# A change to a kernel

A Trainium2 kernel in raw Bass. Each change is traced through the code before it is run; then its result is given, and at the end why.

## The inputs

From the reference program:

~~~python
D_MODEL = 1024
BATCH = 1
SEQ = 256
DEPTH = 2
CHUNK = 64
N_META = 16
N_PAD = CHUNK - N_META
N_MIXERS = 2
RMS_EPS = 1e-6
L2_EPS = 1e-6
GDN_QK_HEADS = 8
GDN_V_HEADS = 16
GDN_HEAD_DIM = 128
GDN_CONV = 4
GDN_KEY_DIM = GDN_QK_HEADS * GDN_HEAD_DIM
GDN_VAL_DIM = GDN_V_HEADS * GDN_HEAD_DIM
GDN_QKV_DIM = 2 * GDN_KEY_DIM + GDN_VAL_DIM
GDN_IN = GDN_QKV_DIM + GDN_VAL_DIM + 2 * GDN_V_HEADS
ML_HEADS = 4
ML_QK_DIM = 128
ML_V_DIM = 256
ML_GATE_CAP = 15.0
ML_QK_TOT = ML_HEADS * ML_QK_DIM
ML_V_TOT = ML_HEADS * ML_V_DIM
ML_IN = 2 * ML_QK_TOT + 2 * ML_V_TOT + 2 * ML_HEADS
FFN_DIM = 2816
FFN_CONV = 3
N_GDN_LAYERS = (DEPTH + 1) // 2
N_ML_LAYERS = DEPTH // 2
CONV_WIDTH = 512
CONV_K = 3
SWA_HEADS = 8
SWA_KV_HEADS = 2
SWA_HEAD_DIM = 64
WINDOW = 128
SWA_BLOCK = 128
GLA_HEADS = 4
GLA_DK = 64
GLA_DV = 128
GLA_GATE_RANK = 16
GLA_GATE_TAU = 16.0
GLA_CHUNK = 64
MLA_HEADS = 4
MLA_Q_RANK = 256
MLA_KV_RANK = 128
MLA_NOPE = 64
MLA_ROPE = 32
MLA_V = 128
MLA_BLOCK = 128
def setup_inputs(seed=0):
    out = dict(first_inputs(seed))
    for name, value in second_inputs(seed + 1).items():
        if name != "x":
            out[name + "_2"] = value
    return out
def setup_inputs(seed=0):
    import zlib
    import numpy as np
    out = dict(_drawn_inputs(seed))
    spreads = {}
    factors = {'ev_sinks_2': 8.0,
     'od_gla_w_gate_2': 3.784,
     'od_gla_b_gate_2': 8.0,
     'od_gla_norm_g_2': 8.0,
     'od_mla_q_norm_g_2': 8.0,
     'od_mla_kv_norm_g_2': 8.0}
    for name, (base, spread) in spreads.items():
        noise = np.random.default_rng([zlib.crc32(name.encode()), seed]).standard_normal(out[name].shape)
        drawn = base * np.exp(spread * noise) if base else spread * noise
        out[name] = __import__('jax').numpy.asarray(drawn.astype(out[name].dtype))
    for name, factor in factors.items():
        out[name] = (out[name] * factor).astype(out[name].dtype)
    return out
~~~

## The kernel

This version passes the check below. Parts that the changes do not touch are left out, as marked.

~~~python
from contextlib import ExitStack
import numpy as np
import concourse.bass as bass
from concourse import mybir
from concourse.alu_op_type import AluOpType as ALU
F32 = mybir.dt.float32
F32R = mybir.dt.float32r
ACT = mybir.ActivationFunctionType
AX = mybir.AxisListType.X
P = 128
D = 1024
KC = D // P
N_META, SEQ = 16, 256
T1 = N_META + SEQ
T2 = SEQ
# ... lines 16 to 18 left out
GK, GV, GD = 8, 16, 128
CHUNKS = ((0, T1 % P), (T1 % P, P), (T1 % P + P, P))
NCH, HEAD_T = len(CHUNKS), T1 % P
LEVELS = [1 << s for s in range(1, HEAD_T.bit_length() - 1)]
NF = NCH - 1
GROWS = 48
# ... lines 25 to 29 left out
FC = FF // P
# ... lines 31 to 33 left out
SLOTS = 4
AHEAD = 3
# ... lines 36 to 42 left out
    def mark(self, name):
        self.seen += 1
        base, turns = self.loop or (0, 1)
        self.table[name] = (base, self.seen, turns)
        return self.sem, 1
    def repeat(self, turns):
        return _Repeat(self, turns)
    def at(self, name, i=None):
        if not self.counted and name not in self.table:
            return self.sem, 1
        base, seen, turns = self.table[name]
        per_turn = self.table.get(("per turn", base), 0)
        if i is None:
            return self.sem, base + (turns - 1) * per_turn + seen
        return self.sem, i * per_turn + (base + seen)
class _Repeat:
    def __init__(self, steps, turns):
        self.steps, self.turns = steps, turns
# ... lines 61 to 91 left out
PHASES = [("gdn_in", "tiles", 48), ("gdn_out", "wide", 16), ("up0", "tiles", 44), ("down0", "wide", 22),
          ("ml_in", "tiles", 25), ("ml_out", "wide", 8), ("up1", "tiles", 44), ("down1", "wide", 22),
          ("ev_in", "tiles", 18), ("ev_out", "wide", 8), ("up2", "tiles", 44), ("down2", "wide", 22),
          ("od_in", "tiles", 17), ("od_out", "wide", 8), ("up3", "tiles", 44), ("down3", "wide", 22)]
FIRST_BLOCK, _n = {}, 0
for _name, _kind, _count in PHASES:
    FIRST_BLOCK[_name] = _n
    _n += _count
NBLOCKS = _n
COUNT = {n: c for n, _, c in PHASES}
# ... lines 102 to 140 left out
def lay_out(a):
# ... lines 142 to 146 left out
    def ffn(gate, up, down):
        both = np.stack([gate.reshape(D, FC, P), up.reshape(D, FC, P)], 2).reshape(D, 2 * f)
        return [tile_blocks(both), wide_blocks(down)]
# ... lines 150 to 158 stand in the diff
    u = a["ffn_w_up"]
    stream += ffn(u[0, :, :f], u[0, :, f:], a["ffn_w_down"][0])
    mlg = np.zeros((D, P), np.float32)
    mlg[:, 0:4], mlg[:, 32:36] = mw[:, 3072:3076], mw[:, 3076:3080]
    stream += [tile_blocks(np.concatenate([mlg, mw[:, :3072]], 1)), wide_blocks(a["ml_w_out"][0])]
# ... lines 164 to 176 left out
    def rows(v):
# ... lines 178 to 182 left out
    for n in range(2):
        cw = np.concatenate([a["ffn_conv_w"][n], a["ffn_conv_b"][n][None]], 0)
        both = np.stack([cw[:, :f].reshape(4, FC, P), cw[:, f:].reshape(4, FC, P)], 2).reshape(4, 2 * f)
        put(f"ffn{n}", per_tile(both))
    put("ev_conv", per_tile(a["ev_conv_w_2"][0]))
# ... lines 188 to 200 left out
    gates = np.concatenate([gw[:, 6160:], gw[:, 6144:6160], gw[:, 6160:]], 1)
# ... lines 202 to 214 left out
def build(nc, stream, params, consts, mla, hs_in, out, table):
# ... lines 216 to 230 left out
    xf, xs = shared("xf", [P, 2 * KC, T1], "xs", [P, 2 * KC, T1])
# ... lines 232 to 240 left out
    big, hf = shared("big", [P, 48, T1], "hf", [P, 48, T1])
    mix = sb("mix", [P, KC, T1])
    cv = sb("cv", [P, 8, T1])
    work = sb("work", [P, WORK])
    bank = [ctx.enter_context(nc.psum_tensor(f"bank{i}", [P, 512], F32)) for i in range(8)]
    def pv(name, k=0, n=1, rows=P):
        lo = AT[name][0] + k
        return par[0:rows, lo:lo + n]
    def cn(name, rows=P, lo=0, cols=None):
        a, b = CAT[name]
        return con[0:rows, a + lo:a + lo + cols if cols else b]
    ones, ident = cn("ones"), cn("ident")
# ... lines 253 to 257 left out
    block_split = sem("block_split")
    block_used = sem("block_used")
    bank_free = sem("bank_free")
# ... lines 261 to 263 left out
    def S(phase, engine):
        key = f"{phase}_{engine}"
        if key not in steps:
            steps[key] = Steps(sem(key), table, key)
        return steps[key]
# ... lines 269 to 282 left out
    def split_hi(act, n, i=0):
        s = n % SLOTS
        act.wait_ge(block_loaded[s], i * (16 * 8 // SLOTS) + 16 * (n // SLOTS + 1))
        if n >= SLOTS:
            act.wait_ge(block_used, i * 8 + (n - SLOTS + 1))
        nc.scalar.activation(whi[:, s, :], raw[:, s, :], ACT.Copy).then_inc(hi_split, 1)
    def split_lo(dve, n, i=0):
        s = n % SLOTS
        dve.wait_ge(hi_split, i * 8 + (n + 1))
        nc.vector.tensor_tensor(wlo[:, s, :], raw[:, s, :], whi[:, s, :].bitcast(F32), ALU.subtract).then_inc(block_split, 1)
    def fourth(phase):
        return FIRST_BLOCK[phase] + AHEAD
    def split_all(engine, split, phase, lo=0, count=None):
        b0 = FIRST_BLOCK[phase] + AHEAD + lo
        n = min(count or COUNT[phase] - lo, NBLOCKS - b0)
        if n >= 16:
            with engine.Fori(0, n // 8) as i:
                for j in range(8):
                    split(engine, b0 + j, i)
        for j in range(n // 8 * 8 if n >= 16 else 0, n):
            split(engine, b0 + j)
    def three(out_, slot, c, hi, lo, start, stop):
        w = slice(c * P, (c + 1) * P)
        nc.tensor.matmul(out_, whi[:, slot, w], hi, start=start, stop=False)
        nc.tensor.matmul(out_, whi[:, slot, w], lo, start=False, stop=False)
        return nc.tensor.matmul(out_, wlo[:, slot, w], hi, start=False, stop=stop)
    def pe_tiles(pe, phase, g0, name, count=None, meanwhile=lambda k: None):
        b0, n = FIRST_BLOCK[phase], count or COUNT[phase]
        T = width(phase)
        mm = nc.tensor.matmul
        for k in range(KC + 1):
            if k < KC:
                w = slice(k * P, (k + 1) * P)
                pe.wait_ge(*S("norm", "act").at(f"{name}_hi{k}"))
                for j in range(AHEAD):
                    o, s = rhs_out(g0 + j, phase), (b0 + j) % SLOTS
                    if k == 0:
                        pe.wait_ge(block_split, b0 + j + 1)
                        pe.wait_ge(bank_free, g0 + j + 1)
                    mm(o, whi[:, s, w], xs[:, k, 0:T], start=(k == 0), stop=False)
                    mm(o, wlo[:, s, w], xs[:, k, 0:T], start=False, stop=False)
            if k:
# ... lines 325 to 327 left out
                for j in range(AHEAD):
                    last = mm(rhs_out(g0 + j, phase), whi[:, (b0 + j) % SLOTS, w], xs[:, KC + k - 1, 0:T], start=False, stop=(k == KC))
                    if k == KC:
                        last.then_inc(block_used, 1)
        def tile(j, i=0):
            g = g0 + j
            pe.wait_ge(block_split, i * 8 + (b0 + j + 1))
            pe.wait_ge(bank_free, i * 8 + (g + 1))
            for k in range(KC):
# ... lines 337 to 345 stand in the diff
        if FIRST_BLOCK[phase] < FIRST_BLOCK["ev_in"]:
            return T1
        return TB if phase in ("up2", "od_in", "up3") else T2
    def rhs_out(g, phase):
        return bank[g % 8][:, 0:width(phase)]
    def wide_done(engine, phase, m):
        if m < 7:
            engine.wait_ge(*S("wide", "pe").at(f"{phase}_m{m}"))
        else:
            engine.wait_ge(block_used, used_after(phase))
    def pe_wide(pe, phase, g0, ready, bank_ready=lambda pe, b: None, meanwhile=lambda m: None):
        b0, n = FIRST_BLOCK[phase], COUNT[phase]
        T = T1 if b0 < FIRST_BLOCK["ev_in"] else T2
        def rows(k, i=None):
            at = k if i is None else i * 8 + k
            lo = n + k if i is None else i * 8 + (n + k)
            pe.wait_ge(block_split, (0 if i is None else i * 8) + (b0 + k + 1))
            ready(pe, k, i)
            for m in range(8):
                if k == 0 and i is None:
                    pe.wait_ge(bank_free, g0 + m + 1)
                    bank_ready(pe, (g0 + m) % 8)
                last = three(rhs_out(g0 + m, phase), (b0 + k) % SLOTS, m, hf[:, at, 0:T], hf[:, lo, 0:T], k == 0, k == n - 1)
                if i is None and k == n - 1 and m < 7:
                    last.then_inc(*S("wide", "pe").mark(f"{phase}_m{m}"))
                    meanwhile(m)
            last.then_inc(block_used, 1)
        if n == 22:
            rows(0)
            with pe.Fori(0, 2) as i:
                for k in range(1, 9):
                    rows(k, i)
            for k in range(17, 22):
                rows(k)
        else:
            for k in range(n):
                rows(k)
# ... lines 383 to 392 left out
        nc.scalar.activation(dst, dst, ACT.Exp, scale=-0.5).then_inc(*S("norm", "act").mark(f"{name}_scale"))
    def pre_pe(pe, name, g):
        pe_sum(pe, name, g, lambda m: sq[:, m, :], T1)
    def pre_act(act, name, g, ready, meanwhile=lambda: None):
# ... lines 397 to 415 left out
    def mix_act(act, name, src, n, ready):
        ready(act)
        for k in range(n):
            nc.scalar.activation(hf[:, k, 0:src(k).shape[1]], src(k), ACT.Copy).then_inc(*S("norm", "act").mark(f"{name}_hi{k}"))
    def mix_dve(dve, name, src, n, ready):
        ready(dve)
        for k in range(n):
            T = src(k).shape[1]
            dve.wait_ge(*S("norm", "act").at(f"{name}_hi{k}"))
            nc.vector.tensor_tensor(hf[:, n + k, 0:T], src(k), hf[:, k, 0:T].bitcast(F32), ALU.subtract
                                    ).then_inc(*S("norm", "dve").mark(f"{name}_lo{k}"))
# ... lines 427 to 533 left out
        for tap in range(1, taps):
# ... lines 535 to 547 left out
    def pairs(engine, pair, steps_=None):
# ... lines 549 to 556 left out
    def ffn_tiles(f, g0, j, i, base):
        t = 2 * j + base
        if f < 2:
            lo = AT[f"ffn{f}"][0]
            W = par[:, lo:lo + 176].rearrange("p (t k) -> p t k", k=4)
# ... lines 562 to 565 left out
    TAIL = 4
    w_bias = head_v[:, 0:8]
    def ffn_act(act, f, g0):
        st, v, b0, c0 = S("ffn", "act"), S("ffn", "dve"), FIRST_BLOCK[f"up{f}"], CONV0[f"up{f}"]
# ... lines 570 to 593 left out
        st, a_, b0 = S("ffn", "dve"), S("ffn", "act"), FIRST_BLOCK[f"up{f}"]
# ... lines 595 to 615 left out
    def ffn_pool(pool, f, g0):
        st, T = S("ffn", "pool"), T1 if f < 2 else T2
        def pair(j, i, base):
# ... lines 619 to 623 left out
            if f < 2:
                pool.wait_ge(*S("ffn", "act").at(f"silu{f}_{base}_{j}", i))
                nc.gpsimd.tensor_tensor(h, cv[:, 2 * j, 0:T], h, ALU.mult).then_inc(*st.mark(f"h{f}_{base}_{j}"))
                pool.wait_ge(*st.at(f"h{f}_{base}_{j}", i))
            else:
                pool.wait_ge(bank_free, ii * 8 + (8 + g0 + base + 2 * j + 2))
            nc.gpsimd.tensor_copy(hi, h).then_inc(*st.mark(f"hi{f}_{base}_{j}"))
            pool.wait_ge(*st.at(f"hi{f}_{base}_{j}", i))
            nc.gpsimd.tensor_tensor(lo, h, hi.bitcast(F32), ALU.subtract).then_inc(conv_taken, 2)
# ... lines 633 to 636 left out
            pe.wait_ge(conv_taken, c if i is None else i * 16 + c)
        return ready
    G, _g = {}, 0
# ... lines 640 to 646 stand in the diff
    def used_after(phase):
        return FIRST_BLOCK[phase] + COUNT[phase]
    at = lambda ap, c: ap[:, CHUNKS[c][0]:CHUNKS[c][0] + CHUNKS[c][1]]
    wk = lambda lo, n: work[:, lo:lo + n]
    flat = lambda ap: ap.rearrange("p a b -> p (a b)")
    over = lambda ap, n: ap.unsqueeze(1).to_broadcast([ap.shape[0], n, ap.shape[1]])
    alone = lambda ap, n: ap.unsqueeze(2).to_broadcast([ap.shape[0], ap.shape[1], n])
# ... lines 654 to 686 left out
    G_tok, bias, el, eG, gt = (tabs[:, NCH * GROWS + n * NCH * GV:NCH * GROWS + (n + 1) * NCH * GV] for n in range(5))
# ... lines 688 to 706 left out
    def gdn_gates_act(act):
        g, a_ = G["gdn_g"], S("gdn", "act")
        A = nc.scalar.activation
        rows = lambda name: pv(name, rows=GROWS)
# ... lines 711 to 716 left out
        A(row_t, row_t, ACT.Exp, scale=-1.0).then_inc(*a_.mark("e"))
        act.wait_ge(*a_.at("e"))
        A(row_t, row_t, ACT.Ln, bias=1.0).then_inc(*a_.mark("softplus"))
# ... lines 720 to 723 left out
        v, a_ = S("gdn", "dve"), S("gdn", "act")
# ... lines 725 to 729 left out
        pl, c0 = S("gdn", "pool"), CONV0["gdn_in"]
# ... lines 731 to 737 left out
        W = par[:, lo:lo + 128].rearrange("p (t k) -> p t k", k=4)
        return [(bank[(G["gdn_in"] + 2 * j + a) % 8], 2 * j + a, W[:, i * 8 + (2 * j + a), :]) for a in range(2)]
    def gdn_in_dve(dve):
        st_, g0, b0 = S("gin", "dve"), G["gdn_in"], FIRST_BLOCK["gdn_in"]
# ... lines 742 to 748 left out
        st_, g0, b0, c0 = S("gin", "act"), G["gdn_in"], FIRST_BLOCK["gdn_in"], CONV0["gdn_in"]
# ... lines 750 to 775 left out
        m, v, a_, pl = S("gdn", "pe"), S("gdn", "dve"), S("gdn", "act"), S("gdn", "pool")
# ... lines 777 to 1068 left out
        m, v, a_, pl = S("gdn", "pe"), S("gdn", "dve"), S("gdn", "act"), S("gdn", "pool")
        A = nc.scalar.activation
# ... lines 1071 to 1079 left out
        A(rk_row, rk_row, ACT.Exp, scale=-0.5).then_inc(*a_.mark("rk"))
# ... lines 1081 to 1244 left out
        m, v, a_, pl = S("gdn", "pe"), S("gdn", "dve"), S("gdn", "act"), S("gdn", "pool")
        tt, ts, stt = nc.vector.tensor_tensor, nc.vector.tensor_scalar, nc.vector.scalar_tensor_tensor
# ... lines 1247 to 1410 left out
        nc.vector.tensor_tensor(hf[:, 16 + k, :], big[:, 32 + k, :], hf[:, k, :].bitcast(F32), ALU.subtract).then_inc(*S("norm", "dve").mark(f"gdn_lo{k}"))
# ... lines 1412 to 1415 left out
        m, v, a_, pl = S("gdn", "pe"), S("gdn", "dve"), S("gdn", "act"), S("gdn", "pool")
        tt = nc.gpsimd.tensor_tensor
# ... lines 1418 to 1464 left out
    vt = work[:, 3640:4408].rearrange("p (b d) -> p b d", b=3)
# ... lines 1466 to 1468 left out
        A = nc.scalar.activation
# ... lines 1470 to 1475 left out
        A(i_row, i_row, ACT.Identity, bias=pv("ml_ib", rows=MH)).then_inc(*s.mark("ib"))
        A(f_row, f_row, ACT.Identity, bias=pv("ml_fb", rows=MH)).then_inc(*s.mark("fb"))
        act.wait_ge(*s.at("fb"))
        A(i_row, i_row, ACT.Tanh, scale=1.0 / GATE_CAP).then_inc(*s.mark("i"))
        A(f_row, f_row, ACT.Tanh, scale=1.0 / GATE_CAP).then_inc(*s.mark("tf"))
# ... lines 1481 to 1484 left out
        A(s_row, s_row, ACT.Exp, scale=-GATE_CAP).then_inc(*s.mark("ef"))
        act.wait_ge(*s.at("ef"))
        A(s_row, s_row, ACT.Ln, bias=1.0).then_inc(*s.mark("lf"))
    def scan(dve, s, tag, src, other, op, T, meanwhile=lambda n: None):
# ... lines 1489 to 1500 left out
        b0, g0 = FIRST_BLOCK["ml_in"], G["ml_in"]
# ... lines 1502 to 1507 left out
        s, a_ = S("ml", "dve"), S("ml", "act")
        ts, stt, tt = nc.vector.tensor_scalar, nc.vector.scalar_tensor_tensor, nc.vector.tensor_tensor
# ... lines 1510 to 1530 left out
        mx = scan(dve, s, "m", f_row, t4_row, ALU.max, T1, lambda n: ml_tile_dve(dve, between[n]) if n in between else None)
# ... lines 1532 to 1537 left out
        g0, b0, a_ = G["ml_in"], FIRST_BLOCK["ml_in"], S("ml", "act")
# ... lines 1539 to 1546 left out
        m, v, a_, pl = S("ml", "pe"), S("ml", "dve"), S("ml", "act"), S("ml", "pool")
# ... lines 1548 to 1553 left out
        def weights(h):
            if h:
                pe.wait_ge(*v.at(f"P{h - 1}"))
                pe.wait_ge(*a_.at(f"em{h - 1}"))
            else:
                pe.wait_ge(*v.at("ctok"))
            sel = ident[0:MH, h:h + 1].to_broadcast([MH, P])
            mm(bank[0][:, 0:T1], sel, cmax_row, start=True, stop=True)
            mm(bank[1][:, 0:T1], sel, m_row, start=True, stop=True).then_inc(*m.mark(f"rows{h}"))
            for b, (lo, n) in enumerate(JB):
                last = mm(bank[2][0:n, OFF[b]:OFF[b] + T1 - lo], big[:, 4 + h, lo:lo + n], big[:, h, lo:T1], start=True, stop=True)
            last.then_inc(*m.mark(f"S{h}"))
# ... lines 1566 to 1596 left out
        m, v, a_ = S("ml", "pe"), S("ml", "dve"), S("ml", "act")
        A = nc.scalar.activation
        def weights(h):
            act.wait_ge(*m.at(f"rows{h}"))
            if h > 1:
                act.wait_ge(*v.at(f"den{h - 2}"))
            A(em[h % 2], bank[1][:, 0:T1], ACT.Exp, scale=-1.0).then_inc(*a_.mark(f"em{h}"))
            act.wait_ge(*v.at(f"Z{h}"))
            A(zbuf[:, 0:416], zbuf[:, 0:416], ACT.Exp, scale=-1.0).then_inc(*a_.mark(f"Ea{h}"))
            A(zbuf[0:16, 416:432], zbuf[0:16, 416:432], ACT.Exp, scale=-1.0).then_inc(*a_.mark(f"E{h}"))
# ... lines 1607 to 1635 left out
        m, v, a_ = S("ml", "pe"), S("ml", "dve"), S("ml", "act")
        ts, stt, tt = nc.vector.tensor_scalar, nc.vector.scalar_tensor_tensor, nc.vector.tensor_tensor
# ... lines 1638 to 1641 left out
        def weights(h):
            dve.wait_ge(*m.at(f"rows{h}"))
            if h:
                dve.wait_ge(*v.at(f"P{h - 1}"))
            for b, (lo, n) in enumerate(JB):
                ts(zbuf[0:n, OFF[b]:OFF[b] + T1 - lo], bank[0][0:n, lo:T1], work[0:n, 2180 + 4 * b + h:2181 + 4 * b + h], 0.0,
                   ALU.subtract, ALU.max).then_inc(*v.mark(f"Z{h}" if b == 2 else f"Z{h}{b}"))
            dve.wait_ge(*m.at(f"S{h}"))
            dve.wait_ge(*a_.at(f"E{h}"))
            if h > 1:
                dve.wait_ge(*m.at(f"n{h - 2}2"))
            tt(pbuf[h % 2][:, 0:416], zbuf[:, 0:416], bank[2][:, 0:416], ALU.mult).then_inc(*v.mark(f"Pa{h}"))
            tt(pbuf[h % 2][0:16, 416:432], zbuf[0:16, 416:432], bank[2][0:16, 416:432], ALU.mult).then_inc(*v.mark(f"P{h}"))
# ... lines 1655 to 1674 left out
        v, pl = S("ml", "dve"), S("ml", "pool")
# ... lines 1676 to 1680 left out
    X = lambda k: hs[:, k, N_META:T1]
# ... lines 1682 to 1687 left out
    def ln_in_row(pe, n):
        name, g = f"ln{n}", G[f"lm{n}"]
        def meanwhile(m):
            if m == 6:
                sums_pe(pe, name + "m", ln_src(name), g, ((0, True, False), (YSUM, False, False)), T2)
        return meanwhile
# ... lines 1694 to 1697 left out
        name, g, a_ = f"ln{n}", G[f"lm{n}"], S("norm", "act")
# ... lines 1699 to 1711 left out
    def ln_dve(dve, n, which, layer, phase, wide, split):
        name, g = f"ln{n}", G[f"lm{n}"]
        st, a_ = S("norm", "dve"), S("norm", "act")
        stt = nc.vector.scalar_tensor_tensor
# ... lines 1716 to 1739 left out
        for m in range(KC):
            stt(yt(m), bank[g % 8][:, 0:T2], -1.0 / D, yt(m), ALU.mult, ALU.add).then_inc(*st.mark(f"{name}_c{m}"))
            if m == KC - 1:
                dve.wait_ge(*st.at(f"{name}_c{m}"))
                nc.vector.memset(w_bias[:, 0:1], 0.0).then_inc(bank_free, 1)
# ... lines 1745 to 1753 left out
    def residual_dve(dve, n, which, layer):
        st = S("norm", "dve")
        dve.wait_ge(*S("norm", "act").at(f"ln{n}v_scale"))
        for m in range(KC):
            nc.vector.scalar_tensor_tensor(yt(m), yt(m), pv(which, 2 * layer * KC + m), rs[:, 0, 0:T2], ALU.mult, ALU.mult
                                           ).then_inc(*st.mark(f"ln{n}_g{m}"))
    def residual_act(act, n, which, layer):
        for m in range(KC):
# ... lines 1762 to 1773 stand in the diff
        for t, (fn, scale) in enumerate(OD_KINDS):
            bk, wb = bank[(g0 + t) % 8], w_bias[:, t % 8:t % 8 + 1]
            split_hi(act, b0 + t + TAIL)
# ... lines 1777 to 1779 left out
            nc.scalar.activation(big[:, t, 0:T2], bk[:, 0:T2], fn, scale=scale, bias=wb).then_inc(bank_free, 1)
    def od_in_dve(dve):
        g0, b0, v = G["od_in"], FIRST_BLOCK["od_in"], S("od", "dve")
        dve.wait_ge(*S("norm", "act").at("ln1v_scale"))
        for t in range(COUNT["od_in"]):
            u = bank[(g0 + t) % 8][:, 0:T2]
            dve.wait_ge(block_used, b0 + t + 1)
# ... lines 1787 to 1798 left out
    vswa = spare[:, 1024:1280].rearrange("p (b d) -> p b d", b=2)
# ... lines 1800 to 1802 left out
    def attn_pe(pe, ph, units, vtok, meanwhile=lambda n: None):
        m, v, a_ = S(ph, "pe"), S(ph, "dve"), S(ph, "act")
        mm = nc.tensor.matmul
        U = len(units)
        for n in range(QB):
            W = 128 * (n + 1)
            per = 512 // W
            if n:
                pe.wait_ge(*a_.at("out0"))
            for u, (q, k) in enumerate(units):
                b, o = u // per, (u % per) * W
                last = mm(bank[b][:, o:o + W], q[:, n * 128:(n + 1) * 128], k[:, 0:W], start=True, stop=True)
            last.then_inc(*m.mark(f"s{n}"))
            meanwhile(2 * n)
            for us in halves(U):
                pe.wait_ge(*v.at(f"p{n}_{us[0]}"))
                for j in range(n + 1):
                    for u in us:
                        t = j * U + u
                        last = nc.tensor.transpose(bank[t // 4][:, (t % 4) * 128:(t % 4 + 1) * 128],
                                                   probs[:, u * W + j * 128:u * W + (j + 1) * 128], ident)
                        if t % 4 == 3:
                            last.then_inc(*m.mark(f"t{n}_{t // 4}"))
            meanwhile(2 * n + 1)
            for t in range((n + 1) * U // 4):
                pe.wait_ge(*a_.at(f"t{n}_{t}"))
            for u in range(U):
                for j in range(n + 1):
                    o, w = vtok(u, j)
                    t = j * U + u
                    last = mm(o, w, ptr[:, t * 128:(t + 1) * 128], start=(j == 0), stop=(j == n))
            last.then_inc(*m.mark(f"o{n}"))
    def attn_act(act, ph, U, sink, slot, meanwhile=lambda n: None):
        m, v, a_ = S(ph, "pe"), S(ph, "dve"), S(ph, "act")
        A = nc.scalar.activation
        for n in range(QB):
            W = 128 * (n + 1)
            for us in halves(U):
                act.wait_ge(*v.at(f"e{n}_{us[0]}"))
                if sink:
                    es = st8(2)[:, us[0]:us[-1] + 1]
                    A(es, es, ACT.Exp).then_inc(*a_.mark(f"es{n}_{us[0]}"))
                for u in us:
                    p = probs[:, u * W:(u + 1) * W]
                    A(p, p, ACT.Exp, bias=st8(1)[:, u:u + 1]).then_inc(*a_.mark(f"e{n}_{u}"))
            meanwhile(2 * n)
            order = sorted(range((n + 1) * U // 4), key=lambda t: t * 4 % U)
            for t in order:
                act.wait_ge(*m.at(f"t{n}_{t}"))
                A(ptr[:, t * 512:(t + 1) * 512], bank[t][:, :], ACT.Copy).then_inc(*a_.mark(f"t{n}_{t}"))
            meanwhile(2 * n + 1)
            act.wait_ge(*m.at(f"o{n}"))
            A(mix[:, slot:slot + 4, n * 128:(n + 1) * 128], bank[7][:, :].rearrange("p (t i) -> p t i", t=4), ACT.Copy
              ).then_inc(*a_.mark(f"out{n}"))
    def attn_dve(dve, ph, U, scale, mask, sink, meanwhile=lambda n: None):
        m, v, a_ = S(ph, "pe"), S(ph, "dve"), S(ph, "act")
        ts, stt, tt = nc.vector.tensor_scalar, nc.vector.scalar_tensor_tensor, nc.vector.tensor_tensor
        for n in range(QB):
            W = 128 * (n + 1)
            per = 512 // W
            pr = probs[:, 0:U * W].rearrange("p (u w) -> p u w", u=U)
            mk = (mask if n else mask[:, 128:256]).unsqueeze(1).to_broadcast([P, per, W])
            dve.wait_ge(*m.at(f"s{n}"))
            for b in range(U // per):
                stt(pr[:, b * per:(b + 1) * per, :], bank[b][:, :].rearrange("p (u w) -> p u w", u=per), scale, mk,
                    ALU.mult, ALU.add).then_inc(*v.mark(f"s{n}_{b}"))
            dve.wait_ge(*v.at(f"s{n}_{U // per - 1}"))
            for us in halves(U):
                w = slice(us[0], us[-1] + 1)
                mx, ng, es = (st8(k)[:, w] for k in range(3))
                nc.vector.reduce_max(mx, pr[:, w, :], axis=AX).then_inc(*v.mark(f"mx{n}_{us[0]}"))
                dve.wait_ge(*v.at(f"mx{n}_{us[0]}"))
                if sink:
                    tt(mx, mx, pv("sinks", 0, 8)[:, w], ALU.max).then_inc(*v.mark(f"ms{n}_{us[0]}"))
                    dve.wait_ge(*v.at(f"ms{n}_{us[0]}"))
                    tt(es, pv("sinks", 0, 8)[:, w], mx, ALU.subtract).then_inc(*v.mark(f"es{n}_{us[0]}"))
                ts(ng, mx, -1.0, None, ALU.mult).then_inc(*v.mark(f"e{n}_{us[0]}"))
            meanwhile(2 * n)
            for us in halves(U):
                w = slice(us[0], us[-1] + 1)
                es, sm, rc = (st8(k)[:, w] for k in range(2, 5))
                dve.wait_ge(*a_.at(f"e{n}_{us[-1]}"))
                nc.vector.reduce_sum(sm, pr[:, w, :], axis=AX).then_inc(*v.mark(f"sm{n}_{us[0]}"))
                dve.wait_ge(*v.at(f"sm{n}_{us[0]}"))
                if sink:
                    tt(sm, sm, es, ALU.add).then_inc(*v.mark(f"sd{n}_{us[0]}"))
                    dve.wait_ge(*v.at(f"sd{n}_{us[0]}"))
                nc.vector.reciprocal(rc, sm).then_inc(*v.mark(f"r{n}_{us[0]}"))
# ... lines 1891 to 1935 stand in the diff
    LA, LB, RR = (xf[:, 2 * s:2 * s + 2, 0:T2] for s in range(3))
    LB_SUM = LA if (T2 - 1).bit_length() % 2 == 0 else LB
# ... lines 1938 to 1946 left out
    def gla_scores_pe(pe, parts):
        mm = nc.tensor.matmul
        for part in parts:
# ... lines 1950 to 1952 left out
            for h in range(4):
                t, a = divmod(h, 2)
                rows = slice(64 * a, 64 * a + 64)
# ... lines 1956 to 1969 left out
        A, v, a_ = nc.scalar.activation, S("gla", "dve"), S("gla", "act")
# ... lines 1971 to 1981 left out
        v, tt = S("gla", "dve"), nc.vector.tensor_tensor
# ... lines 1983 to 2004 left out
        m, v, a_ = S("gla", "pe"), S("gla", "dve"), S("gla", "act")
# ... lines 2006 to 2013 left out
        last = mm(bank[4][:, 0:T2], ones, csq[2], start=True, stop=True)
# ... lines 2015 to 2031 left out
        m, a_ = S("gla", "pe"), S("gla", "act")
        A = nc.scalar.activation
# ... lines 2034 to 2043 left out
        A(LB, LB, ACT.Exp, scale=-1.0).then_inc(*a_.mark("e"))
        act.wait_ge(*a_.at("e"))
        A(LB, LB, ACT.Ln, bias=1.0).then_inc(*a_.mark("ln"))
# ... lines 2047 to 2061 left out
        m, v, a_, pl = S("gla", "pe"), S("gla", "dve"), S("gla", "act"), S("gla", "pool")
        ts, stt, tt = nc.vector.tensor_scalar, nc.vector.scalar_tensor_tensor, nc.vector.tensor_tensor
# ... lines 2064 to 2093 left out
        a_, pl = S("gla", "act"), S("gla", "pool")
# ... lines 2095 to 2116 left out
        m, v, a_ = S("mla", "pe"), S("mla", "dve"), S("mla", "act")
# ... lines 2118 to 2142 left out
        m, a_ = S("mla", "pe"), S("mla", "act")
        A = nc.scalar.activation
# ... lines 2145 to 2151 left out
        m, a_ = S("mla", "pe"), S("mla", "act")
# ... lines 2153 to 2160 left out
    def mla_norm_dve(dve):
        v, a_ = S("mla", "dve"), S("mla", "act")
        stt, tt = nc.vector.scalar_tensor_tensor, nc.vector.tensor_tensor
# ... lines 2164 to 2171 left out
        for h in range(4):
            tt(krot[h][64:96], krr[64:96], tmp96[64:96], ALU.add).then_inc(*v.mark(f"kr{h + 2}"))
    def mla_dve(dve):
# ... lines 2175 to 2177 left out
        for h in range(4):
# ... lines 2179 to 2184 left out
            tt(qrot[h], qrot[h], tmp96, ALU.add).then_inc(*v.mark(f"q{h}"))
# ... lines 2186 to 2194 left out
    eps_o = con_eps[:, 1:2]
    eps_ln = con_eps[:, 2:3]
    block = ctx.enter_context(nc.Block())
# ... lines 2198 to 2206 stand in the diff
    mix1 = lambda k: mix[:, k, :]
    mix2 = lambda k: mix[:, k, 0:T2]
    @block.sync
# ... lines 2210 to 2213 left out
    def _(pool):
        nc.gpsimd.memset(con_eps[:, 2:3], LN_EPS).then_inc(*S("init", "pool").mark("epsln"))
        nc.gpsimd.memset(con_eps[:, 0:1], RMS_EPS).then_inc(*S("init", "pool").mark("eps"))
        nc.gpsimd.memset(con_eps[:, 1:2], RMS_EPS * GD * L2_EPS).then_inc(*S("init", "pool").mark("epsq"))
        gdn_squares_pool(pool)
        gdn_pool(pool)
# ... lines 2220 to 2226 stand in the diff
    @block.scalar
    def _(act):
        act.wait_ge(hs_loaded, 16)
        act.wait_ge(*S("init", "pool").at("epsq"))
        nc.scalar.preload_act_table_set(LN_EXP)
        pre_act(act, "pre0", G["pre0"], lambda act, m: None, lambda: [split_hi(act, n) for n in range(AHEAD)])
# ... lines 2233 to 2252 left out
        mix_act(act, "ml", mix1, 8, lambda e: e.wait_ge(*S("ml", "dve").at("o31")))
# ... lines 2254 to 2259 left out
        split_all(act, split_hi, "down1", 1)
        nc.scalar.preload_act_table_set(LN_EXP)
        post_act(act, "post3", G["post3"], "down1")
        last_act(act, "post3", "b2")
# ... lines 2264 to 2270 stand in the diff
        nc.scalar.preload_act_table_set(SILU)
        ffn_act(act, 2, G["up2"])
        residual_act(act, 0, "ln_mix", 0)
        split_all(act, split_hi, "down2", 1)
        nc.scalar.preload_act_table_set(LN_EXP)
        ln_act(act, 1, "ln_ffn", 0, 'od_in')
        act.wait_ge(block_used, used_after("down2"))
# ... lines 2278 to 2295 left out
    def _(dve):
        nc.vector.memset(rs[:, 0, 0:1], 0.0).then_inc(bank_free, 8)
# ... lines 2298 to 2315 left out
        mix_dve(dve, "ml", mix1, 8, lambda e: e.wait_ge(*S("ml", "dve").at("o31")))
        split_all(dve, split_lo, "ml_out", 1, COUNT["ml_out"] - 2)
        post_dve(dve, "post2", G["post2"], 5, lambda: split_lo(dve, used_after("ml_out") + AHEAD - 1))
        next_dve(dve, "post2", "pre3", 6, "up1")
        ffn_dve(dve, 1, G["up1"])
# ... lines 2321 to 2329 stand in the diff
        residual_dve(dve, 0, "ln_mix", 0)
        split_all(dve, split_lo, "down2", 1, COUNT["down2"] - 2)
        ln_dve(dve, 1, "ln_ffn", 0, 'od_in', "down2", lambda: split_lo(dve, used_after("down2") + AHEAD - 1))
# ... lines 2333 to 2343 left out
    def _(pe):
# ... lines 2345 to 2356 left out
        pe_tiles(pe, "ml_in", G["ml_in"], "pre2", None, in_wave("pre2"))
        ml_pe(pe)
        pe_wide(pe, "ml_out", G["ml_out"], mix_ready("ml"), meanwhile=post_in_row(pe, "post2", G["post2"]))
        post_pe(pe, "post2", G["post2"])
# ... lines 2361 to 2367 stand in the diff
        pe_tiles(pe, "up2", G["up2"], "ln0", None, ln_wave(0))
        pe_wide(pe, "down2", G["down2"], ffn_ready(2), meanwhile=ln_in_row(pe, 1))
        ln_pe(pe, 1)
        pe_tiles(pe, "od_in", G["od_in"], "ln1", None, ln_wave(1))
        odd_pe(pe)
        pe_wide(pe, "od_out", G["od_out"], mix_ready("od"), meanwhile=ln_in_row(pe, 2))
# ... lines 2374 to 2394 left out
~~~

## The check

Each version is built for the chip and then run in the instruction-level simulator with its race detector on. The run must end, and the outputs must be finite and agree with the reference within bounds. A version can fail by a data race, a semaphore race, a deadlock, NaN or inf, wrong values, a read of memory that it has not written, or a refusal by the build. The simulator fills memory that was never written with NaN and refuses most reads of bytes that still belong to an earlier tile.

## Change 1, to the kernel above

~~~diff
--- before.py
+++ after.py
@@ -150,9 +150,11 @@
     ev, od = a["ev_w_in_2"][0], a["od_w_in_2"][0]
     heads = np.arange(1536, 2048).reshape(8, 64)
     order = np.concatenate([np.r_[heads[t], heads[t + 4]] for t in range(4)])
-    evw = np.concatenate([ev[:, :1536], ev[:, order], ev[:, 2048:]], 1)
+    gates, values, inputs = (ev[:, 512 * s:512 * s + 512] for s in range(3))
+    both = np.stack([values.reshape(D, 4, P), inputs.reshape(D, 4, P)], 2).reshape(D, 1024)
+    evw = np.concatenate([ev[:, order], ev[:, 2048:], both, gates], 1)
     evo = a["ev_w_out_2"][0]
-    evo = np.concatenate([evo[:512], evo[order - 1024]], 0)
+    evo = np.concatenate([evo[order - 1024], evo[:512]], 0)
     kr = od[:, 1936:1968]
     none = np.zeros((D, 48), np.float32)
     odw = np.concatenate([od[:, :1024], od[:, 1040:1936], od[:, 1024:1040], none, kr, none[:, :32]] + [kr[:, SWAP]] * 4, 1)
@@ -337,9 +339,10 @@
                 last = three(rhs_out(g, phase), (b0 + j) % SLOTS, k, xs[:, k, 0:T], xs[:, KC + k, 0:T], k == 0, k == KC - 1)
             last.then_inc(block_used, 1)
         turns = (n - AHEAD) // 8
-        with pe.Fori(0, turns) as i:
-            for j in range(AHEAD, AHEAD + 8):
-                tile(j, i)
+        if turns:
+            with pe.Fori(0, turns) as i:
+                for j in range(AHEAD, AHEAD + 8):
+                    tile(j, i)
         for j in range(AHEAD + turns * 8, n):
             tile(j)
     def width(phase):
@@ -640,7 +643,7 @@
     for name, n in (("pre0", 1), ("gdn_g", 1), ("gdn_in", 32), ("gdn_out", 8), ("post0", 1), ("pre1", 1), ("up0", 44), ("down0", 8),
                     ("post1", 1), ("pre2", 1), ("ml_in", 25), ("ml_out", 8), ("post2", 1), ("pre3", 1), ("up1", 44),
                     ("down1", 8), ("post3", 1),
-                    ("ev_in", 18), ("ev_out", 8), ("lm0", 1), ("lv0", 1), ("up2", 44), ("down2", 8), ("lm1", 1), ("lv1", 1),
+                    ("ev_in", 6), ("ev_out", 8), ("lm0", 1), ("lv0", 1), ("up2", 44), ("down2", 8), ("lm1", 1), ("lv1", 1),
                     ("od_in", 17), ("od_out", 8), ("lm2", 1), ("lv2", 1), ("up3", 44), ("down3", 8), ("lm3", 1), ("lv3", 1)):
         G[name] = _g
         _g += n
@@ -1762,12 +1765,13 @@
             act.wait_ge(*S("norm", "dve").at(f"ln{n}_g{m}"))
             nc.scalar.activation(X(m), yt(m), ACT.Identity, bias=pv(which, (2 * layer + 1) * KC + m)).then_inc(*S("norm", "act").mark(f"ln{n}_x{m}"))
     PHASE_BEFORE = {"up2": "ev_out", "od_in": "down2", "up3": "od_out"}
+    EV_FIRST = 6
     def ev_in_act(act):
         g0, b0 = G["ev_in"], FIRST_BLOCK["ev_in"]
-        for t in range(COUNT["ev_in"]):
+        for t in range(EV_FIRST):
             split_hi(act, b0 + t + TAIL)
             act.wait_ge(block_used, b0 + t + 1)
-            nc.scalar.activation(big[:, t, 0:T2], bank[(g0 + t) % 8][:, 0:T2], ACT.Copy).then_inc(bank_free, 1)
+            nc.scalar.activation(big[:, 12 + t, 0:T2], bank[(g0 + t) % 8][:, 0:T2], ACT.Copy).then_inc(bank_free, 1)
     OD_KINDS = [(ACT.Identity, 0.125)] * 2 + [(ACT.Identity, 1.0)] * 6 + [(ACT.Silu, 1.0)] * 4 + [(ACT.Identity, 1.0)] * 5
     def od_in_act(act):
         g0, b0, a_, v = G["od_in"], FIRST_BLOCK["od_in"], S("od", "act"), S("od", "dve")
@@ -1891,45 +1895,219 @@
                 dve.wait_ge(*v.at(f"r{n}_{us[0]}"))
                 tt(pr[:, w, :], pr[:, w, :], rc.unsqueeze(2).to_broadcast([P, len(us), W]), ALU.mult).then_inc(*v.mark(f"p{n}_{us[0]}"))
             meanwhile(2 * n + 1)
-    def swa_units():
-        return [(big[64 * a:64 * a + 64, 12 + t, 0:T2], big[64 * a:64 * a + 64, 16, 0:T2]) for a in range(2) for t in range(4)]
-    def swa_v(u, j):
-        a, t = divmod(u, 4)
-        return bank[7][64 * a:64 * a + 64, t * 128:(t + 1) * 128], vswa[:, j, 64 * a:64 * a + 64]
+    JOBS = ((0, range(8)), (1, range(0, 4)), (1, range(4, 8)))
+    SCORE_BANKS = ((0, 1), (2, 3), (0, 1))
+    swa_p = [wk(1024 * j, 1024) for j in range(3)]
+    swa_t = [wk(3072 + 1024 * j, 1024) for j in range(3)]
+    swa_s = lambda j, k: wk(6144 + 40 * j + 8 * k, len(JOBS[j][1]))
+    def swa_scores(pe, j):
+        n, us = JOBS[j]
+        W = 128 * (n + 1)
+        per = 512 // W
+        if j == 0:
+            pe.wait_ge(bank_free, 8 + G["ev_out"])
+        if j == 2:
+            pe.wait_ge(*S("swa", "act").at("t0_1"))
+        for i, u in enumerate(us):
+            a, t = divmod(u, 4)
+            rows = slice(64 * a, 64 * a + 64)
+            last = nc.tensor.matmul(bank[SCORE_BANKS[j][i // per]][:, i % per * W:i % per * W + W], big[rows, 12 + t, n * 128:(n + 1) * 128],
+                                    big[rows, 16, 0:W], start=True, stop=True)
+        last.then_inc(*S("swa", "pe").mark(f"s{j}"))
+    def swa_transposes(pe, j):
+        n, us = JOBS[j]
+        W, U = 128 * (n + 1), len(us)
+        pe.wait_ge(*S("swa", "dve").at(f"p{j}"))
+        for t in range(8):
+            kb, i = divmod(t, U)
+            last = nc.tensor.transpose(bank[SCORE_BANKS[j][t // 4]][:, t % 4 * 128:t % 4 * 128 + 128],
+                                       swa_p[j][:, i * W + kb * 128:i * W + kb * 128 + 128], ident)
+            if t % 4 == 3:
+                last.then_inc(*S("swa", "pe").mark(f"t{j}_{t // 4}"))
+    def swa_values(pe, j):
+        n, us = JOBS[j]
+        U = len(us)
+        pe.wait_ge(*S("swa", "act").at(f"t{j}_1"))
+        for i, u in enumerate(us):
+            a, t = divmod(u, 4)
+            rows = slice(64 * a, 64 * a + 64)
+            for kb in range(n + 1):
+                s = kb * U + i
+                last = nc.tensor.matmul(bank[7 - n][rows, t * 128:(t + 1) * 128], vswa[:, kb, rows], swa_t[j][:, s * 128:s * 128 + 128],
+                                        start=(kb == 0), stop=(kb == n))
+        last.then_inc(*S("swa", "pe").mark(f"o{j}"))
+    def ev_tile_pe(pe, j):
+        n = FIRST_BLOCK["ev_in"] + j
+        pe.wait_ge(block_split, n + 1)
+        if j < EV_FIRST + 2:
+            pe.wait_ge(bank_free, 8 + G["ev_out"])
+        else:
+            pe.wait_ge(*S("ev", "act" if j < 16 and j % 2 == 0 else "dve").at(f"tile{j - 2}"))
+        for k in range(KC):
+            last = three(bank[4 + j % 2][:, 0:T2], n % SLOTS, k, xs[:, k, 0:T2], xs[:, KC + k, 0:T2], k == 0, k == KC - 1)
+        last.then_inc(block_used, 1)
     def even_pe(pe):
-        m = S("swa", "pe")
+        ev_tile_pe(pe, 6)
         pe.wait_ge(bank_free, 8 + G["ev_out"])
-        for j in range(2):
-            last = nc.tensor.transpose(bank[6][:, j * 128:(j + 1) * 128], big[:, 17, j * 128:(j + 1) * 128], ident)
-        last.then_inc(*m.mark("vt"))
-        attn_pe(pe, "swa", swa_units(), swa_v)
+        for b in range(2):
+            last = nc.tensor.transpose(bank[6][:, b * 128:(b + 1) * 128], big[:, 17, b * 128:(b + 1) * 128], ident)
+        last.then_inc(*S("swa", "pe").mark("vt"))
+        swa_scores(pe, 0)
+        ev_tile_pe(pe, 7)
+        swa_scores(pe, 1)
+        ev_tile_pe(pe, 8)
+        swa_transposes(pe, 0)
+        ev_tile_pe(pe, 9)
+        swa_values(pe, 0)
+        swa_scores(pe, 2)
+        ev_tile_pe(pe, 10)
+        swa_transposes(pe, 1)
+        ev_tile_pe(pe, 11)
+        swa_values(pe, 1)
+        ev_tile_pe(pe, 12)
+        swa_transposes(pe, 2)
+        ev_tile_pe(pe, 13)
+        swa_values(pe, 2)
+        for j in range(14, 18):
+            ev_tile_pe(pe, j)
     def even_act(act):
-        act.wait_ge(*S("swa", "pe").at("vt"))
-        nc.scalar.activation(vswa, bank[6][:, 0:256].rearrange("p (b d) -> p b d", b=2), ACT.Copy).then_inc(*S("swa", "act").mark("vt"))
-        attn_act(act, "swa", 8, True, 4)
-    def even_pool(pool):
-        pl = S("swa", "pool")
-        pool.wait_ge(bank_free, 8 + G["ev_out"])
+        v, m, a_ = S("swa", "dve"), S("swa", "pe"), S("swa", "act")
+        A = nc.scalar.activation
+        b0 = FIRST_BLOCK["ev_in"]
+        def tile(j):
+            split_hi(act, b0 + j + TAIL)
+            if j < 14 and j % 2 == 0:
+                act.wait_ge(block_used, b0 + j + 1)
+                A(cv[:, (j - 6) // 2, 0:T2], bank[4][:, 0:T2], ACT.Copy).then_inc(*S("ev", "act").mark(f"tile{j}"))
+        def exps(j):
+            n, us = JOBS[j]
+            W = 128 * (n + 1)
+            act.wait_ge(*v.at(f"e{j}"))
+            for i in range(len(us)):
+                p = swa_p[j][:, i * W:(i + 1) * W]
+                A(p, p, ACT.Exp, bias=swa_s(j, 1)[:, i:i + 1]).then_inc(*a_.mark(f"e{j}_{i}"))
+            A(swa_s(j, 2), swa_s(j, 2), ACT.Exp).then_inc(*a_.mark(f"e{j}"))
+        def transposed(j):
+            for t in range(2):
+                act.wait_ge(*m.at(f"t{j}_{t}"))
+                A(swa_t[j][:, 512 * t:512 * t + 512], bank[SCORE_BANKS[j][t]][:, :], ACT.Copy).then_inc(*a_.mark(f"t{j}_{t}"))
+        def out_(j):
+            n, us = JOBS[j]
+            rows = slice(0, P) if n == 0 else slice(us[0] * 16, us[0] * 16 + 64)
+            act.wait_ge(*m.at(f"o{j}"))
+            A(mix[rows, 0:4, n * 128:(n + 1) * 128], bank[7 - n][rows, :].rearrange("p (t i) -> p t i", t=4), ACT.Copy).then_inc(*a_.mark(f"o{j}"))
+        def high(k):
+            A(hf[:, k, 0:T2], mix[:, k, 0:T2], ACT.Copy).then_inc(*S("norm", "act").mark(f"ev_hi{k}"))
+        act.wait_ge(*m.at("vt"))
+        A(vswa, bank[6][:, 0:256].rearrange("p (b d) -> p b d", b=2), ACT.Copy).then_inc(*a_.mark("vt"))
+        tile(6)
+        exps(0)
+        tile(7)
+        tile(8)
+        transposed(0)
+        tile(9)
+        exps(1)
+        out_(0)
+        tile(10)
+        transposed(1)
+        tile(11)
+        exps(2)
+        out_(1)
+        tile(12)
+        transposed(2)
+        tile(13)
+        out_(2)
+        act.wait_ge(*a_.at("o2"))
+        for k in range(4):
+            high(k)
         for t in range(4):
-            nc.gpsimd.tensor_tensor(cv[:, t, 0:T2], big[:, 4 + t, 0:T2], big[:, 8 + t, 0:T2], ALU.mult).then_inc(*pl.mark(f"z{t}"))
+            tile(14 + t)
+            act.wait_ge(*S("ev", "dve").at(f"tile{14 + t}"))
+            high(4 + t)
+    def even_dve(dve):
+        v, m, a_, e = S("swa", "dve"), S("swa", "pe"), S("swa", "act"), S("ev", "dve")
+        ts, stt, tt = nc.vector.tensor_scalar, nc.vector.scalar_tensor_tensor, nc.vector.tensor_tensor
+        b0 = FIRST_BLOCK["ev_in"]
+        mask, sinks = cn("swa_mask"), pv("sinks", 0, 8)
+        def tile(j):
+            split_lo(dve, b0 + j + TAIL)
+            if j < 14 and j % 2:
+                z = cv[:, (j - 7) // 2, 0:T2]
+                dve.wait_ge(block_used, b0 + j + 1)
+                dve.wait_ge(*S("ev", "act").at(f"tile{j - 1}"))
+                tt(z, z, bank[5][:, 0:T2], ALU.mult).then_inc(*e.mark(f"tile{j}"))
+            if j >= 14:
+                dve.wait_ge(block_used, b0 + j + 1)
+                dve.wait_ge(*v.at(f"z{j - 14}_2"))
+                tt(mix[:, 4 + j - 14, 0:T2], cv[:, 4 + j - 14, 0:T2], bank[4 + j % 2][:, 0:T2], ALU.mult).then_inc(*e.mark(f"tile{j}"))
+        def taps(t):
+            o, z = cv[:, 4 + t, 0:T2], cv[:, t, 0:T2]
+            w = [pv("ev_conv", 3 * t + 2 - tap) for tap in range(3)]
+            dve.wait_ge(*e.at(f"tile{7 + 2 * t}"))
+            ts(o, z, w[0], None, ALU.mult).then_inc(*v.mark(f"z{t}_0"))
+            for tap in (1, 2):
+                dve.wait_ge(*v.at(f"z{t}_{tap - 1}"))
+                stt(o[:, tap:], z[:, 0:T2 - tap], w[tap], o[:, tap:], ALU.mult, ALU.add).then_inc(*v.mark(f"z{t}_{tap}"))
+        def masked(j):
+            n, us = JOBS[j]
+            W, U = 128 * (n + 1), len(us)
+            per = 512 // W
+            pr = swa_p[j].rearrange("p (u w) -> p u w", u=U)
+            mk = (mask if n else mask[:, 128:256]).unsqueeze(1).to_broadcast([P, per, W])
+            mx, ng, es = (swa_s(j, k) for k in range(3))
+            sk = sinks[:, us[0]:us[-1] + 1]
+            dve.wait_ge(*m.at(f"s{j}"))
+            for b in range(2):
+                stt(pr[:, b * per:(b + 1) * per, :], bank[SCORE_BANKS[j][b]][:, :].rearrange("p (u w) -> p u w", u=per), 64 ** -0.5, mk,
+                    ALU.mult, ALU.add).then_inc(*v.mark(f"s{j}_{b}"))
+            dve.wait_ge(*v.at(f"s{j}_1"))
+            nc.vector.reduce_max(mx, pr, axis=AX).then_inc(*v.mark(f"mx{j}"))
+            dve.wait_ge(*v.at(f"mx{j}"))
+            tt(mx, mx, sk, ALU.max).then_inc(*v.mark(f"ms{j}"))
+            dve.wait_ge(*v.at(f"ms{j}"))
+            tt(es, sk, mx, ALU.subtract).then_inc(*v.mark(f"es{j}"))
+            ts(ng, mx, -1.0, None, ALU.mult).then_inc(*v.mark(f"e{j}"))
+        def weights(j):
+            n, us = JOBS[j]
+            W, U = 128 * (n + 1), len(us)
+            pr = swa_p[j].rearrange("p (u w) -> p u w", u=U)
+            es, sm, rc = (swa_s(j, k) for k in range(2, 5))
+            dve.wait_ge(*a_.at(f"e{j}"))
+            nc.vector.reduce_sum(sm, pr, axis=AX).then_inc(*v.mark(f"sm{j}"))
+            dve.wait_ge(*v.at(f"sm{j}"))
+            tt(sm, sm, es, ALU.add).then_inc(*v.mark(f"sd{j}"))
+            dve.wait_ge(*v.at(f"sd{j}"))
+            nc.vector.reciprocal(rc, sm).then_inc(*v.mark(f"r{j}"))
+            dve.wait_ge(*v.at(f"r{j}"))
+            tt(pr, pr, alone(rc, W), ALU.mult).then_inc(*v.mark(f"p{j}"))
+        def low(k):
+            dve.wait_ge(*S("norm", "act").at(f"ev_hi{k}"))
+            tt(hf[:, 8 + k, 0:T2], mix[:, k, 0:T2], hf[:, k, 0:T2].bitcast(F32), ALU.subtract).then_inc(*S("norm", "dve").mark(f"ev_lo{k}"))
+        tile(6)
+        masked(0)
+        tile(7)
+        weights(0)
+        tile(8)
+        masked(1)
+        tile(9)
+        weights(1)
+        taps(0)
+        tile(10)
+        masked(2)
+        tile(11)
+        weights(2)
+        taps(1)
+        tile(12)
+        taps(2)
+        tile(13)
+        taps(3)
+        tile(14)
+        for k in range(4):
+            low(k)
         for t in range(4):
-            pool.wait_ge(*S("swa", "dve").at(f"z{t}_2"))
-            nc.gpsimd.tensor_tensor(mix[:, t, 0:T2], cv[:, 4 + t, 0:T2], big[:, t, 0:T2], ALU.mult).then_inc(*pl.mark(f"y{t}"))
-    def even_dve(dve):
-        v, pl = S("swa", "dve"), S("swa", "pool")
-        def conv_taps(taps):
-            for tap in taps:
-                for t in range(4):
-                    w = pv("ev_conv", 3 * t + 2 - tap)
-                    o, z = cv[:, 4 + t, 0:T2], cv[:, t, 0:T2]
-                    if tap == 0:
-                        dve.wait_ge(*pl.at(f"z{t}"))
-                        nc.vector.tensor_scalar(o, z, w, None, ALU.mult).then_inc(*v.mark(f"z{t}_0"))
-                    else:
-                        dve.wait_ge(*v.at(f"z{t}_{tap - 1}"))
-                        nc.vector.scalar_tensor_tensor(o[:, tap:], z[:, 0:T2 - tap], w, o[:, tap:], ALU.mult, ALU.add
-                                                       ).then_inc(*v.mark(f"z{t}_{tap}"))
-        attn_dve(dve, "swa", 8, 64 ** -0.5, cn("swa_mask"), True, lambda n: conv_taps(((0,), (1, 2), (), ())[n]))
+            if t:
+                tile(14 + t)
+            low(4 + t)
     GR, NG = 16, T2 // 16
     PH = 64 // GR
     GLA_PARTS = ((0, 1), (2, 3), (4, 5), ())
@@ -2198,9 +2376,6 @@
     xk = lambda k: y[:, k, :]
     def mix_ready(name):
         return lambda pe, k, i: pe.wait_ge(*S("norm", "dve").at(f"{name}_lo{k}"))
-    def even_done(e):
-        e.wait_ge(*S("swa", "pool").at("y3"))
-        e.wait_ge(*S("swa", "act").at("out1"))
     def odd_done(e):
         e.wait_ge(*S("gla", "dve").at("o3"))
         e.wait_ge(*S("mla", "act").at("out1"))
@@ -2220,7 +2395,6 @@
         ffn_pool(pool, 0, G["up0"])
         ml_pool(pool)
         ffn_pool(pool, 1, G["up1"])
-        even_pool(pool)
         ffn_pool(pool, 2, G["up2"])
         odd_pool(pool)
         ffn_pool(pool, 3, G["up3"])
@@ -2264,7 +2438,6 @@
         ev_in_act(act)
         nc.scalar.preload_act_table_set(LN_EXP)
         even_act(act)
-        mix_act(act, "ev", mix2, 8, even_done)
         split_all(act, split_hi, "ev_out", 1)
         nc.scalar.preload_act_table_set(LN_EXP)
         ln_act(act, 0, "ln_mix", 0, 'up2')
@@ -2321,9 +2494,8 @@
         split_all(dve, split_lo, "down1", 1, COUNT["down1"] - 2)
         post_dve(dve, "post3", G["post3"], 7, lambda: split_lo(dve, used_after("down1") + AHEAD - 1))
         last_dve(dve, "post3", "b2")
-        split_all(dve, split_lo, "ev_in", 1, COUNT["ev_in"])
+        split_all(dve, split_lo, "ev_in", 1, EV_FIRST)
         even_dve(dve)
-        mix_dve(dve, "ev", mix2, 8, even_done)
         split_all(dve, split_lo, "ev_out", 1, COUNT["ev_out"] - 2)
         ln_dve(dve, 0, "ln_mix", 0, 'up2', "ev_out", lambda: split_lo(dve, used_after("ev_out") + AHEAD - 1))
         ffn_dve(dve, 2, G["up2"])
@@ -2361,7 +2533,7 @@
         pe_tiles(pe, "up1", G["up1"], "pre3", None, in_wave("pre3"))
         pe_wide(pe, "down1", G["down1"], ffn_ready(1), meanwhile=post_in_row(pe, "post3", G["post3"]))
         post_pe(pe, "post3", G["post3"])
-        pe_tiles(pe, "ev_in", G["ev_in"], "b2")
+        pe_tiles(pe, "ev_in", G["ev_in"], "b2", EV_FIRST)
         even_pe(pe)
         pe_wide(pe, "ev_out", G["ev_out"], mix_ready("ev"), meanwhile=ln_in_row(pe, 0))
         ln_pe(pe, 0)
~~~

### Trace

1. The hunks in order.
   - `lay_out`: the ev_in columns are reordered to q, k, v, interleaved values/inputs, gates; the ev_out rows are swapped.
   - `pe_tiles`: the `Fori` is skipped when `turns` is 0.
   - `G`: ev_in counts 6 in place of 18, so later g and banks shift.
   - `ev_in_act`: six tiles go to `big[:, 12..17]`.
   - The SWA block: `swa_*` and `ev_tile_pe` are new, and even_pe/act/dve are rewritten. They touch, among others, banks 0-7, `work`, `cv`, `mix`, `hf`, and semaphores ev/swa/norm/block_split/block_used.
   - `even_done`, `even_pool` and the `mix_act`/`mix_dve` calls for ev are removed.
   - The dve `split_all` and `pe_tiles` for ev_in take `EV_FIRST`.

2. Columns. Tiles 0-3 are q, and `ev[:, 2048:]` gives k (4) and v (5), landing in `big` 12-15, 16 and 17. The stack puts values t at tile 6+2t and inputs t at 7+2t. Gates are 14-17. The old product used `big[4+t]*big[8+t]`, which is values times inputs, then gate `big[t]`. The new order agrees. Attention now fills mix 0-3 and conv fills 4-7, matching the swapped `evo`. This closes.

3. Numbering. Summing the table gives G: up1 133, down1 177, post3 185, ev_in 186, ev_out 192, lm0 200. With n=6, `turns = (6-3)//8 = 0`, and tiles 3-5 run plainly. ev_in uses banks 2-7. Its six copies bring bank_free to 8+192 = 200, which is what the new waits `8 + G["ev_out"]` ask. ev_out uses banks 192%8=0 to 7 in order of m.

4. Block splits, with b the first ev_in block. ev_in splits b+4..b+9 (dve: lo=1, count 6, from b+3+1). `tile(j)` splits b+j+4, so j=6..17 gives b+10..b+21. Then `split_all(..., "ev_out", 1)` begins at b+18+4 = b+22. No gap appears.

5. Can the three queues wait in a cycle?
   - First trip: PE does tile 6, vt, scores 0, tile 7 (split b+8, already done). ACT does vt, tile 6, then waits e0, which DVE gives after s0. `weights(0)` follows DVE tile 7, which needs ACT's b+11 split after `exps(0)`; that split needs block_used b+8, given by PE tile 7.
   - Middle: PE tile 10 needs split b+11 and ACT tile 8, both ahead of p1. `transposed(0)` waits t0, which PE issues before tile 9.
   - Last: `transposed(2)` needs p2, which DVE makes before tile 12. DVE tile 13 needs ACT tile 13's split, which follows `transposed(2)`. PE tile 15 waits DVE tile 13, and PE has already issued transposes 2.
   
   No cycle is found.

6. Does `hf` overwrite live `big`, since `shared("big", ..., "hf", ...)` makes one memory? hf 0-15 are written, and hf 12-15 cover q. `low(4..7)` follow ev_hi4 and later, which follow `act.wait_ge(*a_.at("o2"))`, after all scores. `big` 16 and 17 are not written. This closes.

7. SWA banks.
   - Scores 0 use banks 0 and 1; transposes 0 wait p0, after the masked reads.
   - Scores 2 reuse banks 0 and 1 after `t0_1`, the last ACT copy from them.
   - Job 1 uses banks 2 and 3.
   - Values for n=0 go to bank 7, and for n=1 to bank 6, rows 0-63 then 64-127. Each head's two matmuls are consecutive, and jobs 1 and 2 take different quadrants, so the Trainium skill's PSUM page, where a starting matmul clears written bits over the bank and the quadrants written, breaks no sum.
   - Bank 6's v copy precedes `t0_1` on ACT, hence values 1.
   - Could ACT's read of bank 6 for job 1 meet PE's values 2 on the same bank? They use different quadrants, which that page allows.

8. Work memory: each job has its own 1024 for `swa_p` and `swa_t`, with statistics up to 6264. `WORK` is in left-out lines, so no total is formed. Every statistics slot is written by DVE before ACT's exps. `cv` 4-7 is written by `taps` before the gate multiply, guarded by `z{t}_2`.

9. Banks 4 and 5 among tiles 6-17. Tile 8 (bank 4) waits ACT tile 6. Tile 9 (bank 5) waits DVE tile 7. Tile 14 waits ACT tile 12, tile 15 waits DVE tile 13, tile 16 (bank 4) waits DVE tile 14, and tile 17 (bank 5) waits DVE tile 15. Each reuse is ordered. The reads of tiles 16 and 17 come last: `tt(mix[:, 4 + j - 14, 0:T2], ..., bank[4 + j % 2][:, 0:T2], ALU.mult)`. Which PE wait covers those two reads before ev_out writes banks 4 and 5?

10. PE's next work is `pe_wide` with k=0.
    - `block_split >= b+18+0+1 = b+19` is met by the split of block b+18, made at the start of DVE `tile(14)`.
    - `ready` waits `ev_lo0`, which DVE issues right after `tile(14)`, before tiles 15-17. In the removed `mix_dve`, lo0 came after `even_done`, that is, after every evacuation.
    - `pe.wait_ge(bank_free, g0 + m + 1)` asks 193 to 200. The counter has stood at 200 since ev_in's six copies, and DVE's reads of tiles 14-17 do not touch it.
    - `bank_ready` is the default and does nothing.

    So the first row passes for all m=0..7 without needing lo1.

11. The schedule that follows: PE tile 17 needs only DVE tile 15. PE issues its 24 matmuls, then 12 for m=0..3, then m=4 with `start=True` into bank (192+4)%8 = 4. DVE after tile 15 must still do `low(5)` (waiting for ev_hi5 from ACT), then the split in tile 16, then read bank 4; later it does `low(6)` and tile 17's read of bank 5. Does DVE's `block_used >= b+17` help? It orders PE's tile 16 before the read, not the read before PE's later write. No semaphore sent after the tile 16 or 17 reads is waited on by PE before m=4 and m=5. `ev_lo6` and `ev_lo7` do follow those reads, but they are awaited only at k=6 and k=7.

12. The 36 matmuls may leave DVE time enough in a typical run, yet nothing orders the accesses. The Trainium skill's PSUM page says that a TensorE write and a VectorE read of one bank and quadrant at once collide, and that the guard must be a semaphore per bank and quadrant. Here all four quadrants of banks 4 and 5 are affected.

13. Weighing: layout, split counts, queue order and the hf/big overlap hold. The unguarded pair is the DVE read of tile 16 in bank 4 (then tile 17 in bank 5) against ev_out's first-row matmuls for m=4 and 5. The missing order is present on every schedule; wrong values would follow only if PE wins. The forecast is a data race on PSUM.

Verdict before the run: it fails with a data race (chance of passing: 8 in 100).

### Result

The version failed with a data race.

~~~text
PsumBankConflict: PSUM bank conflict (core 0): PE WRITE(bank4) and the earlier DVE READ(bank4) both use PSUM bank 4, partitions 0-31, and nothing orders them: the earlier instruction is DVE instruction #1198 and engine PE is only synchronized with DVE instructions through #1195.
Prior Instruction I-6035 : DVE TensorTensor wait:S[swa_dve]>=39 out=[dt.float32@mix_set+1632:[[2176, 128], [1, 256]]] in=[dt.float32@cv_set+1632:[[2176, 128], [1, 256]], dt.float32@bank4_set:[[512, 128], [1, 256]]] op=AluOpType.mult  update:S[ev_dve]++1
Current Instruction I-12409 :  PE Matmult wait:S[bank_free]>=197 out=[dt.float32@bank4_set:[[512, 128], [1, 256]]] in=[dt.float32r@hf_set:[[13056, 128], [1, 256]], dt.float32r@whi_set+3584:[[4096, 128], [1, 128]]] start_tensor_calc=True stop_tensor_calc=False tile_size=(128, 128) tile_position=(0, 0) 
~~~

## Trying a fix

Steps 10 and 11 found it: DVE #1198 writes `mix_set+1632` (slot 6), so it is tile 16 reading bank 4; PE's `bank_free>=197` is m=4 of ev_out. Bank 5 and tile 17 share the slip. `bank_ready` must wait for each read.

~~~diff
--- before.py
+++ after.py
@@ -2536,5 +2536,6 @@
         pe_tiles(pe, "ev_in", G["ev_in"], "b2", EV_FIRST)
         even_pe(pe)
-        pe_wide(pe, "ev_out", G["ev_out"], mix_ready("ev"), meanwhile=ln_in_row(pe, 0))
+        pe_wide(pe, "ev_out", G["ev_out"], mix_ready("ev"),
+                lambda pe, b: pe.wait_ge(*S("ev", "dve").at(f"tile{12 + b}")) if b in (4, 5) else None, meanwhile=ln_in_row(pe, 0))
         ln_pe(pe, 0)
         pe_tiles(pe, "up2", G["up2"], "ln0", None, ln_wave(0))
~~~

Bank 4 now waits for `tile16` and bank 5 for `tile17` before `start=True`. Both marks need only PE tiles already issued, their splits, and ACT's ev_hi5 and ev_hi6, none of which needs ev_out's first row, so no cycle arises. Banks 0-3, 6 and 7 are covered through ev_lo0 and o2. The remaining risk is a hidden fault in the left-out lines, such as the size of `work` or its next users. Chance of passing: 85 in 100.

The patched version passed the check.

The pass confirms that the `tile16` and `tile17` waits order the reads and cause no deadlock here; the patched version was not run on a chip. The patch cures the fault. m=6 and m=7 now queue behind these waits.

"need only PE tiles already issued" omits `z2_2`, `z3_2` and DVE's earlier waits on `ev_hi0` to `ev_hi4`. "`bank_ready` must wait" is too strong: `low(0)` placed after `tile(17)` would also serve, delaying the whole row.

## Why change 1 failed

Before the change, `bank_free` rose after each of the 18 evacuations of ev_in, and `ev_lo0` came only after `even_done`; either one alone ordered the reads of banks 4 and 5 before ev_out's writes.

The deciding rule is the checker's in the message. The Trainium skill's PSUM page adds that a TensorE write overlapping a VectorE read of one bank and quadrant raises an error and corrupts the read, so a run on a chip could return wrong values.

The trace in hindsight. The forecast was right, and steps 10 and 11 decided it: the 193 to 200 thresholds against a count of 200, and the early `ev_lo0`, recount correctly.

Step 8 is false twice. "statistics up to 6264": the last slice starts at 6144 + 80 + 32 = 6256 and is 4 wide, ending at 6260. "Every statistics slot is written by DVE before ACT's exps": only slots 0 to 2 are; `sm` and `rc` are written after them.

Step 13's "only if PE wins" is false: by the PSUM page an overlapping read is corrupted too.

Step 6 rests on the left-out `shared`, step 8 on the left-out `WORK`, and step 12's timing is a guess. The pass of the patched version shows no further fault under this check.

To carry over. When a change moves PSUM evacuations off the counter that a later phase waits on, find for each bank the last read and the wait of the next writer that follows it. A gate such as `ev_lo0` that is moved earlier no longer covers reads issued after it.
